# A change to a kernel

A Trainium2 kernel in Tile for eight cores. Each change is traced through the code before it is run; then its result is given, and at the end why.

## The inputs

From the reference program:

~~~python
D_MODEL = 1024
BATCH = 1
SEQ = 512
DEPTH = 1
CHUNK = 64
HEAD_DIM = 64
A_HEADS = 4
IDX_HEADS = 4
IDX_DIM = 64
TOPK_MAX = 256
A_QBLOCK = 64
B_HEADS = 4
B_PREV_CHUNKS = 8
B_REL_PAST = 256
B_REL_FUTURE = CHUNK - 1
B_REL_SIZE = B_REL_PAST + B_REL_FUTURE + 1
C_HEADS = 4
C_KV_HEADS = 2
WINDOW = 128
C_PREV_CHUNKS = WINDOW // CHUNK - 1
D_HEADS = 4
SB_QBLOCK = 128
T5_BUCKETS = 32
T5_MAX_DIST = 128
T5_HEADS = A_HEADS + C_HEADS
N_BRANCH = 4
BRANCH_WIDTH = 4 * HEAD_DIM
D_FF = -(-(8 * D_MODEL) // (3 * 256)) * 256
ALPHA = (2 * DEPTH) ** 0.25
BETA = (8 * DEPTH) ** -0.25
LN_EPS = 1e-5
NEG_INF = -1e30
IN_WIDTH = sum(IN_SIZES)
kernel_name = 'hybrid_chunk_streaming_block'
_drawn_inputs = setup_float32
def setup_float32(seed: int = 0) -> dict:
    key = jax.random.key(0)
    ks = jax.random.split(key, 14)
    def nrm(k, shape, scale):
        return jax.random.normal(k, shape, jnp.float32) * scale
    return {
        'x': nrm(ks[0], (BATCH, SEQ, D_MODEL), 1.0),
        'w_in': nrm(ks[1], (DEPTH, D_MODEL, IN_WIDTH), D_MODEL ** -0.5),
        'rel_bias_b': nrm(ks[2], (DEPTH, B_REL_SIZE, B_HEADS), 0.5),
        'sinks_c': nrm(ks[3], (DEPTH, C_HEADS), 1.0),
        'w_branch': nrm(ks[4], (DEPTH, N_BRANCH, BRANCH_WIDTH, D_MODEL), BETA * BRANCH_WIDTH ** -0.5),
        'w_out': nrm(ks[5], (DEPTH, D_MODEL, D_MODEL), BETA * D_MODEL ** -0.5),
        'ln_mix_g': 1.0 + nrm(ks[6], (DEPTH, D_MODEL), 0.02),
        'ln_mix_b': nrm(ks[7], (DEPTH, D_MODEL), 0.02),
        'w_ffn_in': nrm(ks[8], (DEPTH, D_MODEL, 2 * D_FF), D_MODEL ** -0.5),
        'w_ffn_out': nrm(ks[9], (DEPTH, D_FF, D_MODEL), BETA * D_FF ** -0.5),
        'ln_ffn_g': 1.0 + nrm(ks[10], (DEPTH, D_MODEL), 0.02),
        'ln_ffn_b': nrm(ks[11], (DEPTH, D_MODEL), 0.02),
        't5_table': nrm(ks[12], (T5_BUCKETS, T5_HEADS), 0.5),
    }
def setup_float32(seed=0):
    import zlib
    import numpy as np
    out = dict(_drawn_inputs(seed))
    spreads = {}
    factors = {'rel_bias_b': 5.977,
     'sinks_c': 22.656,
     'ln_mix_b': 2.751,
     'ln_ffn_g': 8.556,
     'ln_ffn_b': 8.278,
     't5_table': 3.354}
    for name, (base, spread) in spreads.items():
        noise = np.random.default_rng([zlib.crc32(name.encode()), seed]).standard_normal(out[name].shape)
        drawn = base * np.exp(spread * noise) if base else spread * noise
        out[name] = jnp.asarray(drawn.astype(out[name].dtype))
    for name, factor in factors.items():
        out[name] = (out[name] * factor).astype(out[name].dtype)
    return out
def setup_inputs():
    return {k: jnp.asarray(v).astype(jnp.bfloat16) for k, v in setup_float32(0).items()}
~~~

## The kernel

This version passes the check below.

~~~python
import math
import numpy as np
import ml_dtypes
from concourse import mybir
import concourse.bass as bass
from concourse.masks import make_identity
from concourse.kernels.custom_comms.mesh import (
    tile_mesh_allgather_device,
    tile_mesh_alltoall_device,
)
BF = mybir.dt.bfloat16
F = mybir.dt.float32
AF = mybir.ActivationFunctionType
OP = mybir.AluOpType
AX = mybir.AxisListType
ET = mybir.EngineType
G = [list(range(8))]
ALPHA = 2 ** 0.25
EPS = 1e-5
NEG = -1e30
ALLC = ("core_a", "core_b", "hbm")
def input_shard_spec():
    return {
        "x": (None, ALLC, None),
        "w_ffn_out": (None, ALLC, None),
    }
def _bucket(rel):
    n = np.abs(rel)
    large = 8 + (np.log(np.maximum(n, 1).astype(np.float32) / np.float32(8))
                 / np.float32(math.log(16.0)) * np.float32(8)).astype(np.int32)
    large = np.minimum(large, 15)
    return np.where(rel > 0, 16, 0) + np.where(n < 8, n, large)
def _tables():
    u = np.arange(1024)
    sel5 = np.zeros((32, 1024), np.float32)
    sel5[_bucket(np.clip(u - 511, -511, 511)), u] = 1
    k = np.arange(512)
    adm = np.zeros((8, 512), np.float32)
    cm = np.zeros((8, 128), np.float32)
    md = np.zeros((8, 128, 4, 64), np.float32)
    p = np.arange(128)
    for c in range(8):
        adm[c] = np.where(k < 64 * (c + 1), 0.0, NEG)
        for kt in range(4):
            md[c, :, kt, :] = np.where((kt * 128 + p)[:, None] < 64 * c + np.arange(64)[None, :], 0.0, NEG)
    cm[0, :64] = NEG
    sq = np.zeros((8, 128, 4, 64), np.float32)
    for c in range(8):
        for t in range(64):
            sq[c, 64 * (c % 2) + t, c // 2, t] = 0.125
    cst = np.zeros((5, 128, 128), np.float32)
    q = p % 64
    same = (q[:, None] == q[None, :])
    lo, hi = p < 64, p >= 64
    cst[0] = -1.0 * (p[:, None] >= p[None, :])
    cst[1] = same * lo[:, None] * NEG
    cst[2] = same * hi[:, None] * NEG
    cst[3] = same
    cst[4] = same & ~(lo[:, None] & hi[None, :])
    b = lambda a: np.ascontiguousarray(a.astype(ml_dtypes.bfloat16))
    return dict(sel5=b(sel5), adm=b(adm), cm=b(cm), md=b(md.reshape(8, 128, 256)), sq=b(sq.reshape(8, 128, 256)), cst=b(cst.transpose(1, 0, 2)))
def kernel(tc, ins, outs):
    nc = tc.nc
    x, w_in, wbr, wout = ins["x"], ins["w_in"], ins["w_branch"], ins["w_out"]
    wfi, wfo = ins["w_ffn_in"], ins["w_ffn_out"]
    out = outs[0]
    T = {n: nc.inline_tensor(a, name="tb_" + n) for n, a in _tables().items()}
    spid = nc.sync.partition_id()
    gpid = nc.gpsimd.partition_id()
    dma = nc.sync.dma_start
    mm, act, V_, P_, S_ = nc.tensor.matmul, nc.scalar.activation, nc.vector, nc.gpsimd, nc.scalar
    with tc.sbuf_pool(name="sb", bufs=1) as sb, tc.psum_pool(name="ps", bufs=8) as pp, \
            tc.tile_pool(name="dr", bufs=1, space=bass.MemoryType.DRAM) as dr, \
            tc.manual_schedule(engines={ET.PE, ET.Activation, ET.DVE, ET.Pool, ET.SP}):
        share = dict(og0="al0", og1="al1", x1_0="xT0", x1_1="xT1", zp="wg", sg0="rel", t2="th0", t1="th1")
        def st(shape, dt, name):
            return sb.tile(shape, dt, name=name, tag=share.get(name, name))
        def pt(shape, name, dt=F):
            return pp.tile(shape, dt, name=name, tag="ps")
        def wcols(t, c0, n):
            return t[0, :, bass.ds(c0, n)].rearrange("(k p) c -> p k c", p=128)
        def dep(a, b):
            tc.add_manual_dep(a.ins if hasattr(a, "ins") else a, (b.ins if hasattr(b, "ins") else b).name,
                              mybir.DependencyInfo(mybir.DependencyClass.Sync, mybir.DependencyReason.DATA), reason="dma order")
        class Exchange:
            def __init__(self, stream, shared):
                self.cm = tc.collective(replica_groups=G, shared_outs=shared, sems=len(shared), stream=stream)
                self.cc, self.i, self.n = self.cm.__enter__(), 0, len(shared)
            def send(self, o, i, rearrange=None):
                sem = self.cc.sems[self.i]
                pat = dict(rearrange=rearrange) if rearrange else dict(repeat="R p f -> S p R f")
                inc = self.cc.remote_dma_broadcast_einops(o, i, remote_sem=sem, **pat)
                self.cc.wait_inc(sem, inc, acquire=[o])
                self.i += 1
                if self.i == self.n:
                    self.cm.__exit__(None, None, None)
        wz = st([128, 512], BF, "wz")
        V_.memset(wz[:], 0.0)
        xc = st([128, 512], BF, "xc")
        for h in range(2):
            dma(out=xc[64 * h:64 * h + 64, :], in_=x[0, :, 512 * h:512 * h + 512])
        adma = nc.scalar.dma_start
        apid = nc.scalar.partition_id()
        wik = st([128, 8, 68], BF, "wik")
        dma(out=wik[:], in_=w_in[0, :, 1024:1092].rearrange("(k p) c -> p k c", p=128))
        wiq = st([128, 8, 256], BF, "wiq")
        dma(out=wiq[:], in_=w_in[0, :, 768:1024].rearrange("(k p) c -> p k c", p=128))
        lnr = st([128, 4, 512], BF, "lnr")
        V_.memset(lnr[:], 0.0)
        sel2 = st([128, 128], BF, "sel2")
        V_.memset(sel2[:], 0.0)
        V_.memset(sel2[0:1, 0:64], 1.0)
        V_.memset(sel2[32:33, 64:128], 1.0)
        adm2 = st([128, 256], BF, "adm2")
        for j in range(2):
            adma(out=adm2[64 * j:64 * j + 64, :],
                in_=T["adm"][bass.ds(apid, 1), 256 * j:256 * j + 256].broadcast_to([64, 256]))
        nc.scalar.preload_act_table_set("exp_and_others")
        sel5 = st([32, 1024], BF, "sel5")
        adma(out=sel5[:], in_=T["sel5"][:, :])
        t5 = st([32, 8], BF, "t5")
        adma(out=t5[:], in_=ins["t5_table"][:, :])
        rb = st([64, 5, 4], BF, "rb")
        adma(out=rb[:], in_=ins["rel_bias_b"][0, :, :].rearrange("(k p) c -> p k c", p=64))
        off4 = spid * 128 + 256 + 836 * ((spid + 6) // 8) + 512 * (spid // 4) + 256 * ((spid + 2) // 8)
        w4 = st([128, 8, 256], BF, "w4")
        def load_w4(hf):
            for g in range(2):
                i_ = dma(out=w4[:, 4 * hf:4 * hf + 4, 128 * g:128 * g + 128],
                         in_=w_in[0, 512 * hf:512 * hf + 512, bass.ds(off4 + 256 * g, 128)].rearrange("(k p) c -> p k c", p=128))
                if hf == 0 and g == 0:
                    dep(i_, i_ikc)
        xT = [st([128, 8, 4, 64], BF, f"xT{h}") for h in range(2)]
        xTf = [t[:].rearrange("p r k t -> p r (k t)") for t in xT]
        ikT = st([128, 8, 64], BF, "ikT")
        ident = st([128, 128], BF, "ident")
        make_identity(nc, ident[:])
        ex1 = Exchange("e1", [xTf[0], ikT[:], xTf[1]])
        iqz = st([128, 4, 64], BF, "iqz")
        P_.memset(iqz[:], 0.0)
        flip = st([128, 128], BF, "flip")
        P_.memset(flip[:], 0.0)
        P_.affine_select(out=flip[0:64, 0:64], in_=flip[0:64, 0:64], compare_op=OP.not_equal, fill=1.0, base=-63,
                         pattern=[[1, 64]], channel_multiplier=1)
        def warm(n, nm):
            p = pt([128, 512], "pwarm" + nm)
            for i in range(n):
                mm(p[:], lhsT=wz[:, 0:128], rhs=wz[:], start=True, stop=True)
        warm(4, "0")
        xcT = st([128, 8, 64], BF, "xcT")
        p = pt([128, 4, 2, 64], "pxT", BF)
        for k in range(4):
            nc.tensor.transpose(p[:, k, :, :].rearrange("p h t -> p (h t)"), xc[:, 128 * k:128 * k + 128], ident[:])
        V_.tensor_copy(xcT[:].rearrange("p (h k) t -> p k h t", h=2), p[:])
        V_.tensor_copy(flip[64:128, 64:128], flip[0:64, 0:64])
        ex1.send(xTf[0], xcT[:, 0:4, :].rearrange("p k t -> p (k t)"))
        pik = pt([128, 64], "pik")
        for k in range(8):
            for j in range(2):
                mm(pik[64 * j:64 * j + 64, :], lhsT=wik[:, k, 0:64], rhs=xcT[:, k, :], start=(k == 0), stop=(k == 7))
        ikc = st([128, 64], BF, "ikc")
        i_ikc = V_.tensor_copy(ikc[:], pik[:])
        ex1.send(ikT[:], ikc[:])
        ex1.send(xTf[1], xcT[:, 4:8, :].rearrange("p k t -> p (k t)"))
        al = [st([128, 8, 512], BF, f"al{m}") for m in range(2)]
        qr = st([96, 8, 64], BF, "qr")
        gT = st([128, 4, 8, 64], BF, "gT")
        gTx = gT[:].rearrange("p i (h m) t -> p (i h) m t", h=2)
        ex2 = Exchange("e2", [al[0][:], al[1][:], qr[:], gTx])
        admz = st([128, 512], BF, "admz")
        cmz = st([128, 128], BF, "cmz")
        ones = st([128, 128], BF, "ones")
        nones = st([128, 128], BF, "nones")
        ones1k = st([128, 128], BF, "ones1k")
        epst = st([128, 2], F, "epst")
        qz = {b: st([128, 2, 128], BF, "qz" + b) for b in "ABCD"}
        P_.memset(admz[:], 0.0)
        P_.memset(cmz[:], 0.0)
        P_.memset(nones[:], -1.0)
        P_.memset(ones[:], 1.0)
        P_.memset(ones1k[:], 1.0 / 1024)
        P_.memset(epst[:, 0:1], 0.0)
        P_.memset(epst[:, 1:2], EPS)
        for b in "DBCA":
            P_.memset(qz[b][:], 0.0)
        d1 = st([128, 128], BF, "d1")
        d2 = st([128, 128], BF, "d2")
        a_hi = float(np.float32(ml_dtypes.bfloat16(ALPHA)))
        a_lo = float(np.float32(ml_dtypes.bfloat16(ALPHA - a_hi)))
        P_.tensor_scalar(out=d1[:], in0=ident[:], scalar1=a_hi, scalar2=None, op0=OP.mult)
        P_.tensor_scalar(out=d2[:], in0=ident[:], scalar1=a_lo, scalar2=None, op0=OP.mult)
        warm(3, "00")
        piq = pt([128, 2, 64], "piq")
        for m in range(2):
            for k in range(8):
                mm(piq[:, m, :], lhsT=wiq[:, k, 128 * m:128 * m + 128], rhs=xcT[:, k, :], start=(k == 0), stop=(k == 7))
        for h2 in range(2):
            V_.tensor_copy(iqz[64 * h2:64 * h2 + 64, h2::2, :], piq[64 * h2:64 * h2 + 64, :, :])
        piw = pt([128, 4], "piw")
        for j in range(2):
            for k in range(8):
                mm(piw[64 * j:64 * j + 64, :], lhsT=xcT[:, k, :], rhs=wik[:, k, 64:68], start=(k == 0), stop=(k == 7))
        iw = st([128, 4], F, "iw")
        V_.tensor_copy(iw[:], piw[:])
        rel = st([128, 4, 256], F, "rel")
        S = st([128, 256], F, "S")
        for h in range(4):
            ps = pt([128, 256], f"psc{h}")
            for j in range(2):
                mm(ps[64 * j:64 * j + 64, :], lhsT=iqz[:, h, :], rhs=ikT[:, 4 * j:4 * j + 4, :], start=True, stop=True)
            act(out=rel[:, h, :], in_=ps[:], func=AF.Relu)
        for h in range(4):
            V_.scalar_tensor_tensor(out=S[:], in0=rel[:, h, :], scalar=iw[:, h:h + 1],
                                    in1=(adm2[:] if h == 0 else S[:]), op0=OP.mult, op1=OP.add)
        L = st([128, 128], F, "L")
        W = st([128, 256], F, "W")
        def topk(lo, hi):
            for it in range(lo, hi):
                V_.max(out=L[:, 8 * it:8 * it + 8], in_=(S if it == 0 else W)[:])
                if it < 15:
                    V_.match_replace(out=W[:], in_to_replace=L[:, 8 * it:8 * it + 8],
                                     in_values=(S if it == 0 else W)[:], imm_value=-3e38)
        ext5 = st([8, 1024], BF, "ext5")
        extb = st([4, 1024], BF, "extb")
        pe5 = [pt([8, 512], f"pe5{h}") for h in range(2)]
        for h in range(2):
            mm(pe5[h][:], lhsT=t5[:], rhs=sel5[:, 512 * h:512 * h + 512], start=True, stop=True)
        peb = pt([4, 320], "peb")
        for k in range(5):
            mm(peb[:, 256 - 64 * k:320 - 64 * k], lhsT=rb[:, k, :], rhs=flip[0:64, 0:64], start=True, stop=True)
        S_.copy(extb[:, 255:575], peb[:])
        S_.copy(ext5[:, 0:512], pe5[0][:])
        S_.copy(ext5[:, 512:1024], pe5[1][:])
        P_.tensor_copy(extb[:, 0:255], extb[:, 255:256].broadcast_to([4, 255]))
        P_.tensor_copy(extb[:, 575:1024], extb[:, 574:575].broadcast_to([4, 449]))
        wq = st([128, 8, 96], BF, "wq")
        load_w4(0)
        load_w4(1)
        for i, c0 in enumerate((0, 1092, 1860)):
            dma(out=wq[:, :, 32 * i:32 * i + 32], in_=wcols(w_in, spid * 32 + c0, 32))
        mneg = st([128, 4, 64], BF, "mneg")
        selq = st([128, 4, 64], BF, "selq")
        dma(out=selq[:], in_=T["sq"][bass.ds(spid, 1), :, :].rearrange("o p (k q) -> p (o k) q", k=4))
        dma(out=mneg[:], in_=T["md"][bass.ds(spid, 1), :, :].rearrange("o p (k q) -> p (o k) q", k=4))
        wg = st([128, 8, 512], BF, "wg")
        def load_wg(hf):
            return dma(out=wg[:, :, 256 * hf:256 * hf + 256], in_=wcols(w_in, spid * 512 + (3140 + 256 * hf), 256))
        load_wg(0)
        wb = st([128, 4, 2, 1024], BF, "wb")
        def load_wb(i):
            return dma(out=wb[:, i, :, :], in_=wbr[0, i, :, :].rearrange("(k p) c -> p k c", p=128))
        d5 = dr.tile([8, 1024], BF, name="d5")
        db = dr.tile([4, 1024], BF, name="db")
        dma(out=d5[:], in_=ext5[:])
        dma(out=db[:], in_=extb[:])
        dma(out=admz[0:1, :], in_=T["adm"][bass.ds(spid, 1), :])
        biA = st([128, 2, 512], BF, "biA")
        biB = st([128, 2, 512], BF, "biB")
        biC = st([128, 2, 128], BF, "biC")
        def load_bias(t, d, r0, u0, n):
            for h2 in range(2):
                a = d[r0 + h2:r0 + h2 + 1, u0:u0 + 8] if u0 is not None else d[r0 + h2:r0 + h2 + 1, bass.ds(448 - spid * 64, 8)]
                dma(out=t[64 * h2:64 * h2 + 64, :, :], in_=bass.AP(a.tensor, a.offset, [[1, 64], [2048, 2], [1, n]]))
        load_bias(biB, db, 0, None, 512)
        load_bias(biC, d5, 4, 384, 128)
        load_bias(biA, d5, 0, None, 512)
        dma(out=cmz[0:1, :], in_=T["cm"][bass.ds(spid, 1), :])
        snk = st([128, 2], BF, "snk")
        for h2 in range(2):
            dma(out=snk[64 * h2:64 * h2 + 64, :], in_=ins["sinks_c"][0:1, h2::2].broadcast_to([64, 2]))
        cst = st([128, 5, 128], BF, "cst")
        dma(out=cst[:], in_=T["cst"][:, :, :])
        ntri, ndup, m1, m2 = cst[:, 0, :], [cst[:, 1, :], cst[:, 2, :]], cst[:, 3, :], cst[:, 4, :]
        topk(0, 15)
        lnb = st([128, 4, 512], BF, "lnb")
        def ln_row(i):
            p = pt([128, 512], f"plnr{i}")
            mm(p[:], lhsT=sel2[:], rhs=lnr[:, i, :], start=True, stop=True)
            S_.copy(lnb[:, i, :], p[:])
        warm(2, "1")
        blk = [st([128, 512], BF, f"blk{m}") for m in range(2)]
        pb = [pt([128, 512], f"p4_{m}") for m in range(2)]
        for h in range(2):
            for k4 in range(4):
                k = 4 * h + k4
                mm(pb[0][:], lhsT=w4[:, k, 0:128], rhs=xT[h][:, :, k4, :], start=(k == 0), stop=(k == 7))
            for kt in range(4):
                for k4 in range(4):
                    k = 4 * h + k4
                    for j in range(2):
                        mm(pb[1][64 * j:64 * j + 64, 128 * kt:128 * kt + 128], lhsT=xT[h][:, 2 * kt + j, k4, :],
                           rhs=w4[:, k, 128:256], start=(k == 0 and kt == 0), stop=(k == 7 and kt == 3))
        S_.copy(blk[0][:], pb[0][:])
        ex2.send(al[0][:], blk[0][:])
        i_b1 = S_.copy(blk[1][:], pb[1][:])
        ex2.send(al[1][:], blk[1][:])
        pq = pt([96, 512], "pqq")
        for k in range(8):
            mm(pq[:], lhsT=wq[:, k, :], rhs=xT[k // 4][:, :, k % 4, :], start=(k == 0), stop=(k == 7))
        qs = st([96, 512], BF, "qs")
        S_.mul(qs[:], pq[:], 0.125)
        ex2.send(qr[:], qs[:].rearrange("p (s t) -> p s t", s=8), "R p S t -> S p R t")
        load_wg(1)
        i_ = load_wb(3)
        dep(i_, i_b1)
        for i in (1, 2, 0):
            load_wb(i)
        alf = [t[:].rearrange("p r t -> p (r t)") for t in al]
        def qz_D():
            p = pt([128, 2, 64], "pqD")
            for pr in range(2):
                for kt in range(4):
                    mm(p[:, pr, :], lhsT=al[1][:, 4 + pr, 128 * kt:128 * kt + 128], rhs=selq[:, kt, :],
                       start=(pr == 0 and kt == 0), stop=(pr == 1 and kt == 3))
            for h2 in range(2):
                S_.copy(qz["D"][64 * h2:64 * h2 + 64, :, 64 * h2:64 * h2 + 64], p[64 * h2:64 * h2 + 64, :, :])
        def qz_(b):
            bi = "ABC".index(b)
            for h2 in range(2):
                for hf in range(2):
                    r0 = 64 * h2 + 32 * hf
                    P_.tensor_copy(qz[b][r0:r0 + 32, :, 64 * h2:64 * h2 + 64], qr[32 * bi:32 * bi + 32, 2 * h2 + hf::4, :])
        kC = st([128, 2, 128], BF, "kC")
        vCT = st([128, 128], BF, "vCT")
        for kv in range(2):
            for h2 in range(2):
                P_.tensor_copy(kC[64 * h2:64 * h2 + 64, kv, :], alf[0][64 * kv:64 * kv + 64, bass.ds(gpid * 64 + (4 * 512 - 64), 128)])
        P_.tensor_copy(vCT[:], alf[0][:, bass.ds(gpid * 64 + (5 * 512 - 64), 128)])
        qz_("B")
        qz_("C")
        qz_("A")
        half = st([128, 128], F, "half")
        P_.tensor_scalar(out=half[:], in0=m1, scalar1=0.5, scalar2=None, op0=OP.mult)
        gt4 = st([128, 4, 512], BF, "gt4")
        th = [st([128, 512], F, f"th{i}") for i in range(2)]
        pg = {}
        def gate_mm(m, k0=0, k1=8):
            if k0 == 0:
                pg[m] = pt([128, 512], f"pg{m}")
            for k in range(k0, k1):
                mm(pg[m][:], lhsT=wg[:, k, 128 * m:128 * m + 128], rhs=xT[k // 4][:, :, k % 4, :], start=(k == 0), stop=(k == 7))
        def gate_act(m):
            act(out=th[m % 2][:], in_=pg[m][:], func=AF.Tanh, scale=0.5)
            if m < 2:
                return act(out=gt4[:, m, :], in_=th[m % 2][:], func=AF.Copy, scale=0.5, bias=0.5)
        def gate_fin(m, eng):
            return eng.tensor_scalar(out=gt4[:, m, :], in0=th[m % 2][:], scalar1=0.5, scalar2=0.5, op0=OP.mult, op1=OP.add)
        VC = st([128, 128], BF, "VC")
        oT = st([128, 4, 2, 64], BF, "oT")
        sp = [st([128, 4, 128], BF, f"sp{pr}") for pr in range(2)]
        aT = [st([128, 4, 128], BF, f"aT{pr}") for pr in range(2)]
        pD, plB, plA, pZ = {}, {}, {}, {}
        def d_z0(pr, nm, stop):
            p = pt([128, 4, 128], f"{nm}{pr}")
            mm(p[:].rearrange("p k (h q) -> p k h q", h=2), lhsT=ident[:],
               rhs=mneg[:].unsqueeze(2).broadcast_to([128, 4, 2, 64]), start=True, stop=False)
            for kt in range(4):
                mm(p[:, kt, :], lhsT=al[0][:, 6 + pr, 128 * kt:128 * kt + 128], rhs=qz["D"][:, pr, :], start=False,
                   stop=(stop and kt == 3))
            return p
        def b_logits(pr):
            plB[pr] = p = pt([128, 512], f"plB{pr}")
            mm(p[:], lhsT=flip[:], rhs=biB[:, pr, :], start=True, stop=False)
            mm(p[:], lhsT=ones[:], rhs=admz[:], start=False, stop=False)
            mm(p[:], lhsT=qz["B"][:, pr, :], rhs=al[0][:, 2 + pr, :], start=False, stop=True)
        def d_suf(pr):
            pD[pr] = p = d_z0(pr, "pD", False)
            for kt in range(4):
                for k3 in range(kt, 4):
                    mm(p[:, kt, :], lhsT=(ntri if k3 == kt else nones[:]), rhs=sp[pr][:, k3, :], start=False, stop=(kt == 3))
        for m in range(2):
            gate_mm(m)
            gate_act(m)
        def d_first(pr):
            pZ[pr] = d_z0(pr, "pZ", True)
            act(out=sp[pr][:], in_=pZ[pr][:], func=AF.Softplus)
        qz_D()
        d_first(0)
        topk(15, 16)
        L2 = st([64, 128], F, "L2")
        V_.tensor_scalar(out=L2[:], in0=L[64:128, :], scalar1=-1e29, scalar2=None, op0=OP.max)
        mx = st([64, 128], F, "mx")
        V_.tensor_tensor(out=mx[:], in0=L[0:64, :], in1=L2[:, ::-1], op=OP.max)
        thr = st([128, 1], F, "thr")
        V_.tensor_reduce(out=thr[0:64, :], in_=mx[:], axis=AX.X, op=OP.min)
        V_.tensor_copy(thr[64:128, :], thr[0:64, :])
        lt = st([128, 256], BF, "lt")
        eq = st([128, 256], BF, "eq")
        cnt = st([128, 2], F, "cnt")
        cntb = st([128, 2], BF, "cntb")
        V_.tensor_scalar(out=lt[:], in0=S[:], scalar1=thr[:], scalar2=0.0, op0=OP.is_lt, op1=OP.add, accum_out=cnt[:, 0:1])
        V_.tensor_scalar(out=eq[:], in0=S[:], scalar1=thr[:], scalar2=0.0, op0=OP.is_equal, op1=OP.add, accum_out=cnt[:, 1:2])
        V_.tensor_copy(cntb[:], cnt[:])
        d_first(1)
        nc.scalar.preload_act_table_set("exp_and_others")
        mxn, e = {}, {}
        rsm = {b: st([128, 2], F, "rsm" + b) for b in "ABC"}
        es = st([128, 2], F, "es")
        def rmax(p, nm, sink=None):
            m = st([128, 1], F, "mx" + nm)
            mxn[nm] = m[:]
            V_.tensor_reduce(out=m[:], in_=p, axis=AX.X, op=OP.max, negate=True)
            if sink is not None:
                V_.tensor_tensor(out=m[:], in0=m[:], in1=sink, op=OP.min)
        def expo(p, n, nm):
            e[nm] = st([128, n], BF, "e" + nm)
            act(out=e[nm][:], in_=p, func=AF.Exp, bias=mxn[nm], accum_out=rsm[nm[0]][:, int(nm[1]):int(nm[1]) + 1])
        def norm(b):
            if b == "C":
                V_.tensor_add(rsm[b][:], rsm[b][:], es[:])
            V_.reciprocal(rsm[b][:], rsm[b][:])
            for pr in range(2):
                V_.tensor_scalar(out=e[f"{b}{pr}"][:], in0=e[f"{b}{pr}"][:], scalar1=rsm[b][:, pr:pr + 1], scalar2=None, op0=OP.mult)
        nsnk = st([128, 2], F, "nsnk")
        V_.tensor_scalar(out=nsnk[:], in0=snk[:], scalar1=-1.0, scalar2=None, op0=OP.mult)
        b_logits(0)
        sc = st([128, 256], F, "sc")
        V_.tensor_tensor_scan(out=sc[:], data0=eq[:], data1=eq[:], initial=0.0, op0=OP.add, op1=OP.bypass)
        V_.tensor_tensor(out=sc[:], in0=sc[:], in1=eq[:], op=OP.mult)
        b_logits(1)
        pCl = pt([128, 2, 128], "plC")
        for pr in range(2):
            mm(pCl[:, pr, :], lhsT=flip[:], rhs=biC[:, pr, :], start=(pr == 0), stop=False)
            mm(pCl[:, pr, :], lhsT=ones[:], rhs=cmz[:], start=False, stop=False)
            mm(pCl[:, pr, :], lhsT=qz["C"][:, pr, :], rhs=kC[:, pr, :], start=False, stop=(pr == 1))
        for pr in range(2):
            plA[pr] = p = pt([128, 512], f"plA{pr}")
            mm(p[:], lhsT=flip[:], rhs=biA[:, pr, :], start=True, stop=False)
            mm(p[:], lhsT=qz["A"][:, pr, :], rhs=al[0][:, pr, :], start=False, stop=False)
        gate_mm(2, 0, 3)
        pc = pt([128, 1], "pcnt")
        mm(pc[:], lhsT=m1, rhs=cntb[:, 0:1], start=True, stop=False)
        mm(pc[:], lhsT=m2, rhs=cntb[:, 1:2], start=False, stop=True)
        lim = st([128, 1], F, "lim")
        V_.tensor_scalar(out=lim[:], in0=pc[:], scalar1=-384.0, scalar2=0.0, op0=OP.add, op1=OP.max)
        drop = st([128, 256], BF, "drop")
        V_.scalar_tensor_tensor(out=drop[:], in0=sc[:], scalar=lim[:], in1=lt[:], op0=OP.is_gt, op1=OP.add)
        gate_mm(2, 3, 8)
        gate_act(2)
        gate_fin(2, P_)
        rmax(plB[0][:], "B0")
        expo(plB[0][:], 512, "B0")
        rmax(plB[1][:], "B1")
        expo(plB[1][:], 512, "B1")
        mxC = st([128, 2], F, "mxC")
        V_.tensor_reduce(out=mxC[:], in_=pCl[:], axis=AX.X, op=OP.max, negate=True)
        V_.tensor_tensor(out=mxC[:], in0=mxC[:], in1=nsnk[:], op=OP.min)
        V_.tensor_tensor(out=es[:], in0=mxC[:], in1=nsnk[:], op=OP.subtract)
        for pr in range(2):
            mxn[f"C{pr}"] = mxC[:, pr:pr + 1]
        gate_mm(3, 0, 2)
        for pr in range(2):
            for j in range(2):
                mm(plA[pr][:, 256 * j:256 * j + 256], lhsT=ndup[j], rhs=drop[:], start=False, stop=(j == 1))
            rmax(plA[pr][:], f"A{pr}")
        gate_mm(3, 2, 8)
        gate_act(3)
        i_g3 = gate_fin(3, P_)
        ex2.send(gTx, gt4[:].rearrange("p m (s t) -> p m s t", s=8), "R p m S t -> S p R m t")
        for pr in range(2):
            expo(plA[pr][:], 512, f"A{pr}")
        for pr in range(2):
            d_suf(pr)
        act(out=aT[0][:], in_=pD[0][:], func=AF.Exp)
        for pr in range(2):
            expo(pCl[:, pr, :], 128, f"C{pr}")
        act(out=es[:], in_=es[:], func=AF.Exp)
        act(out=aT[1][:], in_=pD[1][:], func=AF.Exp)
        norm("B")
        norm("A")
        pVC = pt([128, 128], "pVC", BF)
        nc.tensor.transpose(pVC[:], vCT[:], ident[:])
        wo = st([128, 8, 1024], BF, "wo")
        for hf in range(4):
            i_ = dma(out=wo[:, 2 * hf:2 * hf + 2, :],
                     in_=wout[0, 256 * hf:256 * hf + 256, :].rearrange("(k p) c -> p k c", p=128))
            if hf == 0:
                for i, n in enumerate(("ln_mix_g", "ln_mix_b", "ln_ffn_g", "ln_ffn_b")):
                    for h in range(2):
                        dma(out=lnr[32 * h:32 * h + 1, i, :], in_=ins[n][:, 512 * h:512 * h + 512])
            if hf == 1:
                dep(i_, i_g3)
        wf1 = st([128, 2, 4, 736], BF, "wf1")
        wf2 = st([128, 3, 1024], BF, "wf2")
        def load_wf1(hf):
            for g in range(2):
                for h in range(2):
                    dma(out=wf1[:, hf, 2 * h:2 * h + 2, 384 * g:384 * g + 352],
                        in_=wfi[0, 512 * h + 256 * hf:512 * h + 256 * hf + 256, bass.ds(spid * 352 + 2816 * g, 352)]
                        .rearrange("(b p) c -> p b c", p=128))
            P_.tensor_copy(wf1[:, hf, :, 352:384], wf1[:, hf, :, 704:736])
        load_wf1(0)
        load_wf1(1)
        x1 = [st([128, 8, 2, 64], BF, f"x1_{h}") for h in range(4)]
        x1f = [t[:].rearrange("p r h t -> p r (h t)") for t in x1]
        ex3 = Exchange("e3", x1f)
        def branch_mm(i):
            p = pt([128, 8, 64], f"py{i}")
            for mt in range(8):
                for pr in range(2):
                    mm(p[:, mt, :], lhsT=wb[:, i, pr, 128 * mt:128 * mt + 128], rhs=oT[:, i, pr, :],
                       start=(pr == 0), stop=(pr == 1))
            return p
        yf = {i: st([128, 8, 64], BF, f"yf{i}") for i in (1, 2, 3)}
        ys = st([128, 8, 64], BF, "ys")
        eT = {}
        def tr_e(nm, n):
            p = pt([128, n // 128, 128], "pt" + nm, BF)
            for kt in range(n // 128):
                nc.tensor.transpose(p[:, kt, :], e[nm][:, 128 * kt:128 * kt + 128], ident[:])
            eT[nm] = st([128, n // 128, 128], BF, "eT" + nm)
            return p
        def pv(po, b, pr, src=None):
            for h2 in range(2):
                for kt in range(4):
                    mm(po[64 * h2:64 * h2 + 64, pr, :], lhsT=al[1][:, "AB?D".index(b) * 2 + pr, 128 * kt + 64 * h2:128 * kt + 64 * h2 + 64],
                       rhs=(eT[f"{b}{pr}"] if src is None else src)[:, kt, 64 * h2:64 * h2 + 64], start=(kt == 0), stop=(kt == 3))
        pB_ = [tr_e(f"B{pr}", 512) for pr in range(2)]
        pA_ = [tr_e(f"A{pr}", 512) for pr in range(2)]
        V_.tensor_copy(eT["B0"][:], pB_[0][:])
        S_.copy(eT["B1"][:], pB_[1][:])
        norm("C")
        V_.tensor_copy(eT["A0"][:], pA_[0][:])
        S_.copy(VC[:], pVC[:])
        poD = pt([128, 2, 64], "poD")
        for pr in range(2):
            pv(poD, "D", pr, aT[pr])
        V_.tensor_copy(oT[:, 3, :, :], poD[:])
        pc_ = [tr_e(f"C{pr}", 128) for pr in range(2)]
        for pr in range(2):
            V_.tensor_copy(eT[f"C{pr}"][:], pc_[pr][:])
        S_.copy(eT["A1"][:], pA_[1][:])
        poB = pt([128, 2, 64], "poB")
        for pr in range(2):
            pv(poB, "B", pr)
        V_.tensor_copy(oT[:, 1, :, :], poB[:])
        poC = pt([128, 2, 64], "poC")
        for pr in range(2):
            for h2 in range(2):
                mm(poC[64 * h2:64 * h2 + 64, pr, :], lhsT=VC[:, 64 * pr:64 * pr + 64],
                   rhs=eT[f"C{pr}"][:, 0, 64 * h2:64 * h2 + 64], start=True, stop=True)
        S_.copy(oT[:, 2, :, :], poC[:])
        py3 = branch_mm(3)
        V_.tensor_tensor(out=yf[3][:], in0=py3[:], in1=gT[:, 3, :, :], op=OP.mult)
        py1 = branch_mm(1)
        V_.tensor_tensor(out=yf[1][:], in0=py1[:], in1=gT[:, 1, :, :], op=OP.mult)
        V_.tensor_tensor(out=ys[:], in0=yf[3][:], in1=yf[1][:], op=OP.add)
        py2 = branch_mm(2)
        S_.copy(yf[2][:], py2[:])
        V_.tensor_tensor(out=yf[2][:], in0=yf[2][:], in1=gT[:, 2, :, :], op=OP.mult)
        V_.tensor_tensor(out=ys[:], in0=ys[:], in1=yf[2][:], op=OP.add)
        poA = pt([128, 2, 64], "poA")
        for pr in range(2):
            pv(poA, "A", pr)
        S_.copy(oT[:, 0, :, :], poA[:])
        nc.scalar.preload_act_table_set("sqrt_and_others")
        pz = pt([128, 512], "pzo")
        mm(pz[:], lhsT=d1[:], rhs=xc[:], start=True, stop=False)
        mm(pz[:], lhsT=d2[:], rhs=xc[:], start=False, stop=False)
        py0 = branch_mm(0)
        yf0 = st([128, 8, 64], BF, "yf0")
        yT = st([128, 8, 64], BF, "yT")
        for k0, k1 in ((0, 3), (3, 8)):
            V_.tensor_tensor(out=yf0[:, k0:k1, :], in0=py0[:, k0:k1, :], in1=gT[:, 0, k0:k1, :], op=OP.mult)
            V_.tensor_tensor(out=yT[:, k0:k1, :], in0=yf0[:, k0:k1, :], in1=ys[:, k0:k1, :], op=OP.add)
        ln_row(0)
        ln_row(1)
        for k in range(8):
            for h in range(2):
                mm(pz[64 * h:64 * h + 64, :], lhsT=yT[:, k, :], rhs=wo[:, k, 512 * h:512 * h + 512], start=False,
                   stop=(k == 7))
        def ln_stats(stats, n, nm):
            mv = st([128, 2], F, "mv" + nm)
            V_.bn_aggr(out=mv[:], in_=stats)
            pm = pt([128, 2], "pm" + nm)
            mm(pm[:], lhsT=half[:], rhs=mv[:], start=True, stop=True)
            if nm == "1":
                warm(6, "w3")
            av = st([128, 2], F, "av" + nm)
            V_.tensor_tensor(out=av[:], in0=pm[:], in1=epst[:], op=OP.add)
            var = st([128, 1], F, "var" + nm)
            act(out=var[:], in_=mv[:, 0:1], func=AF.Square, scale=-1.0, bias=av[:, 0:1])
            act(out=var[:], in_=var[:], func=AF.Sqrt, bias=av[:, 1:2])
            return av[:, 0:1], var
        ln_row(2)
        ln_row(3)
        bs1 = st([128, 6], F, "bs1")
        V_.bn_stats(out=bs1[:], in_=pz[:])
        mean, std = ln_stats(bs1[:], 1, "1")
        t1 = st([128, 512], F, "t1")
        rs1 = st([128, 1], F, "rs1")
        x1b = st([128, 512], BF, "x1b")
        for a in range(2):
            c = slice(256 * a, 256 * a + 256)
            V_.scalar_tensor_tensor(out=t1[:, c], in0=pz[:, c], scalar=mean, in1=lnb[:, 0, c], op0=OP.subtract, op1=OP.mult)
            if a == 0:
                V_.reciprocal(rs1[:], std[:])
            V_.scalar_tensor_tensor(out=x1b[:, c], in0=t1[:, c], scalar=rs1[:], in1=lnb[:, 1, c], op0=OP.mult, op1=OP.add)
            for b in range(2):
                c0 = 256 * a + 128 * b
                p = pt([128, 128], f"px1{a}{b}", BF)
                nc.tensor.transpose(p[:], x1b[:, c0:c0 + 128], ident[:])
                x1c = st([128, 128], BF, f"x1c{a}{b}")
                i_x1 = S_.copy(x1c[:], p[:])
                ex3.send(x1f[2 * a + b], x1c[:])
        warm(4, "w1")
        nc.scalar.preload_act_table_set("silu_and_others")
        i_ = dma(out=wf2[:, 0:2, :], in_=wfo[0, 0:256, :].rearrange("(k p) c -> p k c", p=128))
        dma(out=wf2[0:96, 2, :], in_=wfo[0, 256:352, :])
        dep(i_, i_x1)
        zrt = st([128, 4, 8, 2, 64], BF, "zr")
        zr = [zrt[:, q, :, :, :] for q in range(4)]
        ex4 = Exchange("e4", zr[:3] + [zr[3][:, :, h, :] for h in range(2)])
        x1l = st([128, 512], BF, "x1l")
        P_.tensor_scalar(out=t1[:], in0=t1[:], scalar1=rs1[:], scalar2=None, op0=OP.mult)
        P_.tensor_tensor(out=t1[:], in0=t1[:], in1=lnb[:, 1, :], op=OP.add)
        P_.tensor_tensor(out=x1l[:], in0=t1[:], in1=x1b[:], op=OP.subtract)
        hT = st([128, 3, 512], BF, "hT")
        MM = (128, 128, 96)
        c0 = {"x": 256, "y": 640, "g0": 0, "u0": 384, "g1": 128, "u1": 512}
        pf = {}
        for a in range(2):
            for n in ("x", "y", "g0", "u0", "g1", "u1"):
                if a == 0:
                    pf[n] = pt([128, 512], "pf" + n)
                for b in range(2):
                    for h in range(2):
                        first, last, rhs = a == 0 and b == 0, a == 1 and b == 1, x1[2 * a + b][:, :, h, :]
                        if n == "y":
                            mm(pf[n][64 * h:64 * h + 64, :], lhsT=wf1[:, a, 2 * h + b, 640:704], rhs=rhs, start=first, stop=last)
                        else:
                            mm(pf[n][:], lhsT=wf1[:, a, 2 * h + b, c0[n]:c0[n] + 128], rhs=rhs,
                               start=(first and h == 0), stop=(last and h == 1))
        ut = st([96, 512], F, "ut")
        sg = {m: st([128, 512], F, f"sg{m}") for m in (2, 0, 1)}
        act(out=sg[2][0:96, :], in_=pf["x"][0:96, :], func=AF.Silu)
        V_.tensor_copy(ut[64:96, :], pf["x"][96:128, :])
        V_.tensor_copy(ut[0:64, :], pf["y"][64:128, :])
        V_.tensor_tensor(out=ut[0:64, :], in0=pf["y"][0:64, :], in1=ut[0:64, :], op=OP.add)
        V_.tensor_tensor(out=hT[0:96, 2, :], in0=ut[:], in1=sg[2][0:96, :], op=OP.mult)
        for m in range(2):
            act(out=sg[m][:], in_=pf[f"g{m}"][:], func=AF.Silu)
            V_.tensor_tensor(out=hT[:, m, :], in0=pf[f"u{m}"][:], in1=sg[m][:], op=OP.mult)
        nc.scalar.preload_act_table_set("sqrt_and_others")
        po2 = {}
        def out_mm(mt, ms):
            if mt not in po2:
                po2[mt] = pt([128, 512], f"po2_{mt}")
            for m in ms:
                mm(po2[mt][:], lhsT=wf2[0:MM[m], m, 128 * mt:128 * mt + 128], rhs=hT[0:MM[m], m, :],
                   start=(m == 2), stop=(m == 1))
        out_mm(0, (2, 0))
        out_mm(4, (2, 0))
        out_mm(1, (2, 0))
        zpt = st([128, 4, 2, 512], BF, "zp")
        zp = [zpt[:, q, :, :] for q in range(4)]
        pz2 = {}
        for q in range(4):
            for h in range(2):
                mt = q + 4 * h
                out_mm(mt, (1,) if mt in (0, 4, 1) else (2, 0, 1))
                if h == 0:
                    S_.copy(zp[q][:, h, :], po2[mt][:])
                elif q < 3:
                    V_.tensor_copy(zp[q][:, h, :], po2[mt][:])
                else:
                    V_.tensor_copy(zp[q][:, h, 0:256], po2[mt][:, 0:256])
                    S_.copy(zp[q][:, h, 256:512], po2[mt][:, 256:512])
                if q == 3:
                    ex4.send(zr[q][:, :, h, :], zp[q][:, h, :].rearrange("p (s t) -> p s t", s=8), "R p S t -> S p R t")
            if q < 3:
                ex4.send(zr[q], zp[q].rearrange("p m (s t) -> p m s t", s=8), "R p m S t -> S p R m t")
        og = [st([128, 8, 256], BF, f"og{h}") for h in range(2)]
        ex5 = Exchange("e5", [og[0][:], og[1][:]])
        bs2 = st([128, 2, 6], F, "bs2")
        for q in range(4):
            a = q // 2
            if q % 2 == 0:
                pz2[a] = pt([128, 256], f"pz2{a}")
                mm(pz2[a][:], lhsT=d1[:], rhs=x1b[:, 256 * a:256 * a + 256], start=True, stop=False)
                mm(pz2[a][:], lhsT=d2[:], rhs=x1b[:, 256 * a:256 * a + 256], start=False, stop=False)
                mm(pz2[a][:], lhsT=d1[:], rhs=x1l[:, 256 * a:256 * a + 256], start=False, stop=False)
            o_ = pz2[a][:, 128 * (q % 2):128 * (q % 2) + 128]
            if q < 3:
                for r in range(8):
                    mm(o_, lhsT=zr[q][:, r, :, :], rhs=ident[:], start=False, stop=(q == 1 and r == 7))
            else:
                for h in range(2):
                    for r in range(8):
                        mm(o_[64 * h:64 * h + 64, :], lhsT=zr[q][:, r, h, :], rhs=ident[:], start=False, stop=(r == 7))
            if q % 2 == 1:
                V_.bn_stats(out=bs2[:, a, :], in_=pz2[a][:])
        mean, std = ln_stats(bs2[:], 2, "2")
        t2 = st([128, 512], F, "t2")
        rs2 = st([128, 1], F, "rs2")
        for a in range(2):
            ob = st([128, 256], BF, f"ob{a}")
            V_.scalar_tensor_tensor(out=t2[:, 256 * a:256 * a + 256], in0=pz2[a][:], scalar=mean, in1=lnb[:, 2, 256 * a:256 * a + 256],
                                    op0=OP.subtract, op1=OP.mult)
            if a == 0:
                V_.reciprocal(rs2[:], std[:])
            V_.scalar_tensor_tensor(out=ob[:], in0=t2[:, 256 * a:256 * a + 256], scalar=rs2[:], in1=lnb[:, 3, 256 * a:256 * a + 256],
                                    op0=OP.mult, op1=OP.add)
            ex5.send(og[a][:], ob[:])
            for h in range(2):
                c0 = 512 * h + 256 * a
                dma(out=out[0, :, c0:c0 + 256].rearrange("(r p) d -> p r d", p=64), in_=og[a][64 * h:64 * h + 64, :, :])
~~~

## The check

Each version is built for the chip and then run in the instruction-level simulator with its race detector on. The run must end, and the outputs must be finite and agree with the reference within bounds. A version can fail by a data race, a semaphore race, a deadlock, NaN or inf, wrong values, a read of memory that it has not written, or a refusal by the build. The simulator fills memory that was never written with NaN and refuses most reads of bytes that still belong to an earlier tile. Tile gives a tile its slot at its first write; tiles of one tag take their slots in the order in which the code first writes them, while other ready work may be reordered; a deadlock over slots is found when the kernel is built. The race detector takes semaphore waits and drains, with what follows from them, as order. Queue order serves between TensorE's matmuls and transposes, except in the row-tile case below; on another engine it does not order a compute instruction's write after an earlier compute instruction's read, whatever the distance. It also counts as data races, when nothing orders them, two engines on one PSUM bank and 32-partition quadrant, reads included; two matmuls from different row tiles of one tiling mode into one bank and quadrant; and two Pool instructions in which different Q7 cores both read or both write the same 16 partitions, the cores being counted from each operand's start partition. A wait on an engine's compute instruction covers its earlier compute instructions. Most reads of SBUF or PSUM bytes last written under another tensor's name are refused, padding included.

## Change 1, to the kernel above

~~~diff
--- before.py
+++ after.py
@@ -1,6 +1,7 @@
 import math
 import numpy as np
 import ml_dtypes
+from concourse.libnrt import PhysicalAddress, get_dma_mask_from_physical, logical_to_physical_core_id
 from concourse import mybir
 import concourse.bass as bass
 from concourse.masks import make_identity
@@ -19,6 +20,7 @@
 EPS = 1e-5
 NEG = -1e30
 ALLC = ("core_a", "core_b", "hbm")
+N_ARMS = 512
 def input_shard_spec():
     return {
         "x": (None, ALLC, None),
@@ -30,6 +32,12 @@
                  / np.float32(math.log(16.0)) * np.float32(8)).astype(np.int32)
     large = np.minimum(large, 15)
     return np.where(rel > 0, 16, 0) + np.where(n < 8, n, large)
+def _gather_route(arm):
+    rank = arm.logical % 8
+    phys = [logical_to_physical_core_id(arm.logical - rank + r, arm.node_id_4, trn_type="TRN2") for r in range(8)]
+    assert phys[rank] == arm.pa.phys
+    root = PhysicalAddress.from_phys(phys[0], node_id=arm.node_id_4)
+    return rank, phys, root, [get_dma_mask_from_physical(p, phys[0]) for p in phys]
 def _tables():
     u = np.arange(1024)
     sel5 = np.zeros((32, 1024), np.float32)
@@ -671,7 +679,9 @@
             if q < 3:
                 ex4.send(zr[q], zp[q].rearrange("p m (s t) -> p m s t", s=8), "R p m S t -> S p R m t")
         og = [st([128, 8, 256], BF, f"og{h}") for h in range(2)]
-        ex5 = Exchange("e5", [og[0][:], og[1][:]])
+        cm5 = tc.collective(replica_groups=G, shared_outs=[og[0][:], og[1][:]], sems=2, stream="e5")
+        cc5 = cm5.__enter__()
+        ob = [st([128, 256], BF, f"ob{a}") for a in range(2)]
         bs2 = st([128, 2, 6], F, "bs2")
         for q in range(4):
             a = q // 2
@@ -694,14 +704,23 @@
         t2 = st([128, 512], F, "t2")
         rs2 = st([128, 1], F, "rs2")
         for a in range(2):
-            ob = st([128, 256], BF, f"ob{a}")
             V_.scalar_tensor_tensor(out=t2[:, 256 * a:256 * a + 256], in0=pz2[a][:], scalar=mean, in1=lnb[:, 2, 256 * a:256 * a + 256],
                                     op0=OP.subtract, op1=OP.mult)
             if a == 0:
                 V_.reciprocal(rs2[:], std[:])
-            V_.scalar_tensor_tensor(out=ob[:], in0=t2[:, 256 * a:256 * a + 256], scalar=rs2[:], in1=lnb[:, 3, 256 * a:256 * a + 256],
+            V_.scalar_tensor_tensor(out=ob[a][:], in0=t2[:, 256 * a:256 * a + 256], scalar=rs2[:], in1=lnb[:, 3, 256 * a:256 * a + 256],
                                     op0=OP.mult, op1=OP.add)
-            ex5.send(og[a][:], ob[:])
-            for h in range(2):
-                c0 = 512 * h + 256 * a
-                dma(out=out[0, :, c0:c0 + 256].rearrange("(r p) d -> p r d", p=64), in_=og[a][64 * h:64 * h + 64, :, :])
+        for arm in tc.SwitchCoreId([ET.Pool], n=N_ARMS):
+            rank, phys, root, masks = _gather_route(arm)
+            for a in range(2):
+                cc5.remote_dma(og[a][:, rank, :], ob[a][:], remote_sem=cc5.sems[a], pid=root.pnc, routing_id=root.rid,
+                               dma_engine_mask=masks[rank])
+            if rank == 0:
+                for a in range(2):
+                    cc5.wait_inc(cc5.sems[a], sum(bin(m).count("1") for m in masks), acquire=[og[a][:]])
+        cm5.__exit__(None, None, None)
+        with tc.If(spid == 0):
+            for a in range(2):
+                for h in range(2):
+                    c0 = 512 * h + 256 * a
+                    dma(out=out[0, :, c0:c0 + 256].rearrange("(r p) d -> p r d", p=64), in_=og[a][64 * h:64 * h + 64, :, :])
~~~

### Trace

1. The diff, hunk by hunk.
- Import of `PhysicalAddress`, `get_dma_mask_from_physical`, `logical_to_physical_core_id`; constant `N_ARMS = 512`. No buffers.
- `_gather_route(arm)`: build-time Python giving rank, eight physical ids, the root address, eight engine masks.
- `ex5 = Exchange(...)` becomes `cm5`/`cc5`, with the same shared outs `og[0]`, `og[1]` (tags `al0`, `al1`), two semaphores, stream `e5`.
- `ob` is declared earlier as a list, with names and tags `ob0`, `ob1` as before.
- The last loop now only computes `ob[a]`. Its two sends and four output DMAs leave it.
- A `SwitchCoreId` over 512 arms on Pool sends `ob[a]` to `og[a][:, rank, :]` at the root. The rank-0 arms wait.
- The collective is closed, and the four output DMAs stand under `tc.If(spid == 0)`.

2. The new names and `ob`. Python lists both buffers before `for q in range(4)`. A tile takes a slot at its first write, not at its declaration, so moving the declaration alone moves no slot. `ob0` and `ob1` have separate tags, so neither evicts the other. Trip a=0 writes `ob[0]` from `t2[:, 0:256]`; trip a=1 writes `ob[1]` from `t2[:, 256:512]`. Both cover [128, 256] in full before the switch reads them. `rs2` is produced in trip 0 between the two DVE operations and reused in trip 1. Closed by `out=ob[a][:]`.

3. Shapes of the remote copies. `og[a]` is [128, 8, 256] bf16, so `og[a][:, rank, :]` is [128, 256], or 512 bytes per partition, equal to `ob[a][:]`. Rank 0 writes bytes 0 to 511 of each partition, rank 3 bytes 1536 to 2047, rank 7 bytes 3584 to 4095. The eight destinations are disjoint and fill all 4096 bytes. Does the layout agree with the old exchange? The old `repeat="R p f -> S p R f"` put the sender's rank on the middle axis too. The output view `"(r p) d -> p r d"` with p=64 takes rank r's token p from partition p, half h=0, or 64+p for h=1. That is unchanged. No overlapping write and no layout error.

4. The route. For logical id 13, `rank` is 5 and the base is 13-5=8, so `phys` covers logical ids 8 to 15 and `phys[5]` is the arm's own core, as the assertion requires. For logical 0 the base is 0; for logical 511 the rank is 7 and the base 504. The root is `phys[0]`, hence a group's logical rank 0. Could the assertion stop the build for some arm? It compares the helper's mapping with the arm's own `pa.phys`, both indexed by the same logical id and node. The bodies of those helpers are left out, so a mismatch can be neither shown nor excluded.

5. Semaphore arithmetic. Each sender sends once on `cc5.sems[0]` and once on `cc5.sems[1]`, with `masks[rank]`. The root waits on each for `sum(bin(m).count("1") for m in masks)`, the total of set engines over eight senders, its own copy included. If every mask held 2 engines the target would be 16; with 16 engines each, 128. The Trainium skill's DMA page says that each participating engine's last descriptor is a strongly ordered +1, and that only the full count means all data landed. It also warns that an ordinary SWDGE DMA has all 16 engines post, which would contradict a popcount. Here, however, `dma_engine_mask` picks the engines explicitly, and the target is derived from the same masks. The instruction's exact increment is left out; the printed sum is consistent with a +1 per selected engine.

6. Can several DMAs in flight on one semaphore let the wait pass early? The same page warns of a shared semaphore whose intermediate count is met by another DMA's early completions. The wait here is for the total of all eight transfers, with no intermediate wait and no second round, so every engine of every sender must have posted. `sems[0]` and `sems[1]` are separate, so half a=1 cannot fill half a=0's count. No semaphore race follows.

7. Non-root cores. Ranks 1 to 7 receive nothing in `og` and execute no `wait_inc`. Is any core left waiting? Their semaphores are neither raised nor awaited in the printed lines. Root's wait depends on sends that every arm issues before `if rank == 0`, including root's own sends. No cycle arises among them. The ready signals before a remote write belong to `tc.collective`, whose body is left out; all cores enter and leave it alike, and the switch is traced as arms on one engine.

8. Is the old content of the `og` slots still in use when remote data arrives? `og0` and `og1` reuse the slots of `al[0]` and `al[1]`, last read in attention logits and `pv`. The same `shared_outs` list declares them to the collective as before, and the receiver is still a participating core. Root's own readiness is thus declared by the unchanged argument. `ex4` has also passed by then: each sender's `pz2` needs `zr` data from root, whose `x1` path follows its attention reads. That causal chain covers root's old reads of `al`.

9. The output reads. `acquire=[og[a][:]]` names all bytes of `og[a]`. At root both waits run on Pool before `cm5.__exit__`, and the SP DMAs read `og[a][64 * h:64 * h + 64, :, :]` afterwards. Tile tracks the acquire as access to `og`, so SP needs a wait on Pool, not queue order. On other cores the arm lacks the wait, but the DMAs are skipped by `spid == 0`, so no unwritten `og` is read. `spid` is `nc.sync.partition_id()` and the DMAs are on `nc.sync`, so the engine evaluating the condition is the one that needs it. How a block under `manual_schedule` treats other engines is left out.

10. Who writes `out`? Formerly each core wrote all 512 rows itself. Now ranks 1 to 7 write none of it. Is that a NaN in an output? If the check takes every core's copy, it is. If it takes one copy, that of core 0, root writes four pieces: columns 0 to 255, 512 to 767, 256 to 511, 768 to 1023, all rows, hence the whole tensor. The check's treatment of replicas is left out. This is the largest open point.

11. Engine legality. The remote copies read and write SBUF only, bf16 to bf16, with no cast and no PSUM. They run on Pool. SBUF growth is nil: no new tile, same tags. The removed block's waits were the two `wait_inc` calls in `Exchange.send`; their replacements stand in the rank-0 arms, the only cores that still read `og`.

12. Weighing. Disjoint slices, a total-count wait, separate semaphores and the guarded reads leave no data race or hang in the printed lines. Two risks stay outside them: the unwritten `out` on seven cores, which would show as NaN, and a refusal by the builder of the switch or the conditional. The riskiest new access is root's DMA read of `og[a]` written by seven other cores; it closes at `cc5.wait_inc(cc5.sems[a], sum(...), acquire=[og[a][:]])`. The forecast is a pass, with moderate confidence.

Verdict before the run: it passes the check (chance of passing: 57 in 100).

### Result

The version passed the check.

## Why change 1 passed

A near version read memory that it had not written, or went out of bounds:

~~~text
concourse.bass_interp.WorkerFailure: Worker process crashed during simulation: 2 (exit code 1), 3 (exit code 1), 4 (exit code 1), 5 (exit code 1), 6 (exit code 1), 7 (exit code 1), 8 (exit code 1)
Worker 2 raised RuntimeError: Attempt to read data for sbuf tensor og0_1137 (id: 138) accessed memory that's potentially conflicting with
- al0_192 (line 85, id: 25)
(The other workers' errors are in this exception's `raised`, and on stderr.)
~~~

From that version to this one:

~~~diff
--- before.py
+++ after.py
@@ -720,6 +720,7 @@
                     cc5.wait_inc(cc5.sems[a], sum(bin(m).count("1") for m in masks), acquire=[og[a][:]])
         cm5.__exit__(None, None, None)
-        for a in range(2):
-            for h in range(2):
-                c0 = 512 * h + 256 * a
-                dma(out=out[0, :, c0:c0 + 256].rearrange("(r p) d -> p r d", p=64), in_=og[a][64 * h:64 * h + 64, :, :])
+        with tc.If(spid == 0):
+            for a in range(2):
+                for h in range(2):
+                    c0 = 512 * h + 256 * a
+                    dma(out=out[0, :, c0:c0 + 256].rearrange("(r p) d -> p r d", p=64), in_=og[a][64 * h:64 * h + 64, :, :])
~~~

Seven of the eight cores never receive anything in `og`: every arm sends to `root`, so only rank 0's `og[0]` and `og[1]` are filled. The output reads are therefore legal only there, and `with tc.If(spid == 0):` keeps them there.

The near version differs only by lacking that line; its four `dma(out=out[0, :, ...], in_=og[a][...])` ran on every core. Workers 2 to 8 crashed and worker 1 is not listed, which likely matches ranks 1 to 7 against rank 0. Worker 2's message names `og0` against `al0`. `share` gives `og0` the tag `al0`, so those bytes were last written as attention data. The rule, most reads of bytes last written under another tensor's name are refused, comes from the check and the message. The other workers' texts are not printed.

At rank 0 the eight slices `og[a][:, rank, :]` fill all 8 × 512 = 4096 bytes per partition. The read waits because `acquire=[og[a][:]]` binds later reads of `og[a]` to the full count, summed over all eight masks, each half having its own semaphore.

On a chip. No chip run of this version is shown, and a pass in the simulator leaves that open.

The trace in hindsight. Step 9 decided it: the DMAs "are skipped by `spid == 0`, so no unwritten `og` is read", which the near version's run confirms.

One part of step 9 is false: "both waits run on Pool before `cm5.__exit__`", and with it "SP needs a wait on Pool". By default `wait_inc` executes nothing and holds no engine; the later reads of `og[a]` themselves wait for the count, after the join for the largest count over the arms. Step 7's "neither raised nor awaited" misses the join, which pads the count of ranks 1 to 7 up to root's, and the end of the kernel, which waits for every announced count.

Steps 4, 5, 7, 9 and 10 rested partly on left-out lines: the route helpers, the increment per engine, the ready signals, the conditional block and the treatment of replicas. The pass settles for this check that the build accepts switch and conditional, and that `out` unwritten on seven cores is not a failure.

To carry over. When an all-gather becomes a gather to one core, check that every later read of the destination is confined to the core that receives it, above all where the destination shares a slot with an older tile.
